# A change to a kernel

A Trainium2 kernel in raw Bass for eight cores. Each change is traced through the code before it is run; then its result is given, and at the end why.

## The inputs

From the reference program:

~~~python
D_MODEL = 1024
BATCH = 8
SEQ = 2048
DEPTH = 1
MIX_WIDTH = D_MODEL
CONV_WIDTH = MIX_WIDTH // 2
CONV_K = 3
RET_WIDTH = MIX_WIDTH - CONV_WIDTH
RET_HEADS = 4
RET_HEAD_DIM = RET_WIDTH // RET_HEADS
RET_CHUNK = 128
ROPE_BASE = 10000.0
N_IN_COLS = 3 * CONV_WIDTH + 4 * RET_WIDTH
D_FF = -(-8 * D_MODEL // (3 * 256)) * 256
DN_ALPHA = float((2 * DEPTH) ** 0.25)
DN_BETA = float((8 * DEPTH) ** -0.25)
LN_EPS = 1e-5
N_MOD = 6
def setup_inputs(seed: int = 0) -> dict:
    key = jax.random.key(seed)
    ks = jax.random.split(key, 16)
    d = D_MODEL
    f32 = jnp.float32
    x = jax.random.normal(ks[0], (BATCH, SEQ, d), f32)
    c = jax.random.normal(ks[1], (BATCH, d), f32)
    ada_w = jax.random.normal(ks[2], (DEPTH, d, N_MOD * d), f32) * d ** -0.5
    ada_b = jax.random.normal(ks[3], (DEPTH, N_MOD * d), f32) * 0.01
    w_in = jax.random.normal(ks[4], (DEPTH, d, N_IN_COLS), f32) * d ** -0.5
    v_lo = 3 * CONV_WIDTH + 2 * RET_WIDTH
    w_in = w_in.at[:, :, v_lo:v_lo + RET_WIDTH].multiply(DN_BETA)
    conv_w = jax.random.normal(ks[5], (DEPTH, CONV_K, CONV_WIDTH), f32) * CONV_K ** -0.5
    w_out = jax.random.normal(ks[6], (DEPTH, MIX_WIDTH, d), f32) * MIX_WIDTH ** -0.5 * DN_BETA
    ln1_g = 1.0 + 0.01 * jax.random.normal(ks[7], (DEPTH, d), f32)
    ln1_b = 0.01 * jax.random.normal(ks[8], (DEPTH, d), f32)
    w_gate = jax.random.normal(ks[9], (DEPTH, d, D_FF), f32) * d ** -0.5
    w_up = jax.random.normal(ks[10], (DEPTH, d, D_FF), f32) * d ** -0.5
    w_down = jax.random.normal(ks[11], (DEPTH, D_FF, d), f32) * D_FF ** -0.5 * DN_BETA
    ln2_g = 1.0 + 0.01 * jax.random.normal(ks[12], (DEPTH, d), f32)
    ln2_b = 0.01 * jax.random.normal(ks[13], (DEPTH, d), f32)
    return {"x": x, "c": c, "ada_w": ada_w, "ada_b": ada_b, "w_in": w_in,
            "conv_w": conv_w, "w_out": w_out, "ln1_g": ln1_g, "ln1_b": ln1_b,
            "w_gate": w_gate, "w_up": w_up, "w_down": w_down,
            "ln2_g": ln2_g, "ln2_b": ln2_b}
~~~

## The kernel

This version passes the check below. Parts that the changes do not touch are left out, as marked.

~~~python
import contextlib
import numpy as np
import ml_dtypes
import concourse.bass as bass
import concourse.mybir as mybir
from concourse.bass_utils import run_bass_kernel_spmd
F32 = mybir.dt.float32
BF16 = mybir.dt.bfloat16
U8 = mybir.dt.uint8
AF = mybir.ActivationFunctionType
ALU = mybir.AluOpType
D = 1024
# ... lines 13 to 23 left out
NIT = 18
class Arena:
# ... lines 26 to 29 left out
    def alloc(self, shape_free, dtype, at=None):
        n = int(np.prod(shape_free)) * {F32: 4, BF16: 2, U8: 1}[dtype]
        if at is None:
# ... lines 33 to 36 left out
        if len(shape_free) > 1:
            names = " ".join("d%d" % i for i in range(len(shape_free)))
            ap = ap.rearrange("p (%s) -> p %s" % (names, names), **{"d%d" % i: int(v) for i, v in enumerate(shape_free)})
        return ap
def fillers():
    F = {n: [[], [], [], []] for n in range(NIT)}
    def x(tb, lo, hi):
        return [("x", 8 * tb + dc) for dc in range(lo, hi)]
    def conv(i):
        return [("c1", i), ("c2", i), ("c3", i)]
    def ada(j):
        return [("ada", j)]
    def out(m):
        return [("out", m, 0), ("out", m, 1)]
    def h2(tb, lo, hi):
        return [("h2", 8 * tb + dc) for dc in range(lo, hi)]
    F[0][0] = conv(4)
    c = conv(5)
# ... lines 55 to 61 stand in the diff
    F[7][3] += x(3, 0, 2)
    F[8] = [x(3, 2, 4), x(3, 4, 6), x(3, 6, 8) + ada(7), [("c1", 12)]]
    F[9] = [[("c2", 12)], [("c1", 13)], [("c3", 12)], [("c2", 13)]]
    F[10] = [[("c1", 14)], [("c3", 13)], [("c2", 14)], [("c1", 15)]]
    F[11] = [[("c3", 14)], [], [("c2", 15)], [("c3", 15)]]
    for n in (12, 13, 14):
        a, b = out(2 * n - 24), out(2 * n - 23)
        F[n] = [[a[0]], [a[1]], [b[0]], [b[1]]]
    a, b = out(6), out(7)
    F[15] = [h2(0, 0, 2), h2(0, 2, 4), [a[0]], [a[1]] + h2(0, 4, 5) + [b[0]] + h2(0, 5, 6) + [b[1]]]
    a, b, c, d = out(8), out(9), out(10), out(11)
# ... lines 73 to 78 stand in the diff
    def gu(gi, fi, b, li=None):
        nonlocal k
        P.append(("gu", k, len(loads) - 1 if li is None else li, gi, fi, b, 0))
        k += 1
    for fi in range(3):
        loads.append((0, fi))
        gu(0, fi, 0)
    for fi in range(3):
        gu(0, fi, 1, fi)
        P.append(("aff", fi))
        P.append(("out", 12 + fi))
    extra = {3: [("out", 15), ("h2", 2, 0)], 4: [("h2", 2, 1), ("h2", 2, 2)], 5: [("h2", 2, 3), ("norm", 15)],
             6: [("h2", 3, 0), ("h2", 3, 1)], 7: [("h2", 3, 2), ("h2", 3, 3)]}
    for fi in range(3, 8):
        loads.append((0, fi))
        gu(0, fi, 0)
        gu(0, fi, 1)
        P.append(("aff", fi))
        P.extend(extra[fi])
    for fi in range(8):
        loads.append((0, fi))
        gu(0, fi, 2)
        P.append(("fold", fi))
        gu(0, fi, 3)
        P.append(("aff", 8 + fi))
    P.extend(("dn", 0, n) for n in range(16))
    for fi in range(7):
        loads.append((1, fi))
        for b in range(4):
            gu(1, fi, b)
            if b == 1:
                P.append(("fold", 8 + fi))
    P.extend(("dn", 1, n) for n in range(16))
    for fi in range(7):
        loads.append((2, fi))
        gu(2, fi, 0)
        P.append(("fold", 15 + fi))
        gu(2, fi, 1)
    for fi in range(7):
        loads.append((2, fi))
        gu(2, fi, 2)
        P.append(("dn", 2, fi))
    P.append(("dn", 2, 7))
    for part in (1, 2):
        for fi in range(7):
            P.append(("gu", k, len(loads) - 7 + fi, 2, fi, 3, part))
            k += 1
            if part == 1 and fi % 2 == 0:
                P.append(("dn", 2, 8 + fi // 2))
            if part == 2 and fi in (2, 5):
                P.append(("dn", 2, 12 + fi // 3))
    P.extend(("dn", 2, n) for n in range(14, 16))
    return P, loads
PART = {0: slice(0, 512), 1: slice(0, 256), 2: slice(256, 512)}
def build(S):
    NT = S // 128
# ... lines 135 to 143 left out
    adabg_d = din("ada_bg", [2, D])
# ... lines 145 to 162 left out
    adaw_v = adaw_d.rearrange("(kc p) n -> p kc n", p=128)
    win_v = win_d.rearrange("(kc p) n -> p kc n", p=128)
    wg_v = wg_d.rearrange("(kc p) n -> p kc n", p=128)
    wu_v = wu_d.rearrange("(kc p) n -> p kc n", p=128)
# ... lines 167 to 188 left out
    G_m = A.alloc([D], F32)
    G_f = A.alloc([D], F32)
# ... lines 191 to 236 left out
    h2T = [A.alloc([8, 512], BF16, at=X0 + 8192 * i if i < 2 else K0 + 8192 * (i - 1)) for i in range(NB)]
    xn3 = [A.alloc([D], F32, at=at) for at in (K0 + 24576, K0 + 28672, H0, H0 + 4096)]
    wgu.append(A.alloc([2, 8, 128], BF16, at=K0 + 32768))
    NW = 4
    wgu += [A.alloc([2, 8, 128], BF16, at=X0 + 4096 * i) for i in range(3)]
    adab = [A.alloc([8, 1024], BF16, at=at) for at in (Y0 + 8192, Y0 - 16384)]
    adal = [A.alloc([8, 512], BF16, at=at) for at in (G0, Y0 - 8192)]
    Cs4 = [A.alloc([512], F32, at=Y0 - 16384 + 2048 * i) for i in range(3)] + [Cs]
    yv4 = [A.alloc([512], F32, at=Y0 - 10240 + 2048 * i) for i in range(3)] + [yv]
    ub4 = [A.alloc([514], F32, at=at) for at in (Y0 - 4096, Y0 + 8192, Y0 + 8192 + 2112)] + [ubuf]
    qk_t = [A.alloc([1024], BF16, at=Y0 + 16384 + 2048 * i) for i in range(4)] + [qk_tm[n % 2] for n in range(4, NT)]
    v_t = [A.alloc([512], BF16, at=G0 + 8192 + 1024 * i) for i in range(4)] + [v_tm[n % 2] for n in range(4, NT)]
    sg_t = [A.alloc([512], F32, at=Y0 + 24576 + 2048 * i) for i in range(4)] + [sg[n % 2] for n in range(4, NT)]
# ... lines 250 to 256 stand in the diff
        "act_sc act_h act_v act_sg act_yT act_cs act_qkT act_u16 act_rn act_x1 act_h2 act_si act_x2 "
        "dve_z dve_mod dve_h dve_ada dve_m2 dve_rb dve_u dve_pm dve_yv dve_yc dve_bn dve_mv dve_u32a "
        "dve_res dve_bn1 dve_mv1 dve_nmr1 dve_lng dve_lnb dve_a dve_dn dve_bn2 dve_mv2 dve_lng2 dve_last "
        "pl_c pl_ve pl_rstd pl_nmr pl_qk pl_yret pl_u32 pl_wout pl_ve1 pl_rstd1 pl_wd pl_ve2 pl_rstd2 pl_lnb2"
    ).split()
    with contextlib.ExitStack() as st:
        s = {k: st.enter_context(nc.semaphore(k)) for k in names}
        d_ada = [s["d_ada%d" % i] for i in range(4)]
        d_win = [s["d_win%d" % i] for i in range(7)]
        d_rope = [s["d_rope%d" % i] for i in range(2)]
        d_xt = [s["d_xt%d" % i] for i in range(2)]
        d_wgu = [s["d_wgu%d" % i] for i in range(NW + 3)]
        d_wd = [s["d_wd%d" % i] for i in range(2)]
        d_out = [s["d_out%d" % i] for i in range(4)]
# ... lines 271 to 279 stand in the diff
        AUXL = list(AUX)
        load_last = [max(k for k in range(len(GU)) if GU[k][0] == i) for i in range(len(LOADS))]
        load_first = [min(k for k in range(len(GU)) if GU[k][0] == i) for i in range(len(LOADS))]
        a_done = {(gi, b, t): max(k for k in range(len(GU)) if GU[k][1] == gi and GU[k][3] == b and PART[GU[k][4]].start <= 128 * t) + 1
                  for gi in range(3) for b in range(4) for t in range(4)}
        def wslot(li):
            return li % NW if li < len(LOADS) - 3 else NW + li - (len(LOADS) - 3)
        def wcount(li):
            return 32 * (li // NW + 1 if li < len(LOADS) - 3 else 1)
        def pair(p):
            return 4 if AUX[p] % 2 == 0 else 6
        @block.tensor
        def _(e):
            def mod_columns(w, bk, col):
                for j in range(4):
                    for kc in range(8):
                        ins = e.matmul(ps[bk][:, col + j:col + j + 1], lhsT=w[:, kc, j * 128:(j + 1) * 128],
                                       rhs=sc_bf[:, kc:kc + 1], start=(kc == 0), stop=(kc == 7))
                ins.then_inc(s["pe_ada"], 1)
            def x_group(dc, bk):
                for t in range(4):
                    ins = e.transpose(ps[bk][:, t * 128:(t + 1) * 128], xblk[:, t, dc * 128:(dc + 1) * 128], identf)
                ins.then_inc(s["pe_x"], 1)
# ... lines 303 to 308 stand in the diff
            def proj_tok(n, j0, done):
                tb, t = divmod(n, 4)
                for kc in range(8):
                    for j in (j0, j0 + 1):
                        ins = e.matmul(ps[j], lhsT=hT[tb % 2][:, kc, t * 128:(t + 1) * 128], rhs=win[:, 3 + j, kc, :],
                                       start=(kc == 0), stop=(kc == 7))
                        if kc == 7:
                            ins.then_inc(done, 1)
            def proj_first(t, j, bk):
                for kc in range(8):
                    ins = e.matmul(ps[bk], lhsT=hT[0][:, kc, t * 128:(t + 1) * 128], rhs=win[:, 3 + j, kc, :],
                                   start=(kc == 0), stop=(kc == 7))
                return ins
            e.wait_ge(s["d_idf"], 16)
            e.wait_ge(s["d_x"], 64)
            for dc in range(7):
                x_group(dc, dc + 1)
            e.wait_ge(s["act_sc"], 1)
            for i, blk in enumerate(ADA_FIRST):
# ... lines 328 to 332 left out
            e.wait_ge(s["act_h"], 4)
            e.wait_ge(s["dve_h"], 4)
# ... lines 335 to 339 left out
                proj_conv(1, cc, 4 + cc).then_inc(s["pe_c2"], 1)
            e.wait_ge(d_win[2], 16)
            for cc in range(4):
                e.wait_ge(s["act_cs"], cc + 1)
                proj_conv(2, cc, cc).then_inc(s["pe_c3"], 1)
            e.wait_ge(d_win[3], 16)
            for t in range(4):
                e.wait_ge(s["dve_u"], t + 1)
                proj_first(t, 0, 4 + t).then_inc(s["pe_qk"], 1)
            e.wait_ge(s["d_x"], 128)
            for dc in range(8):
                if dc < 4:
                    e.wait_ge(s["dve_yc"], dc + 1)
# ... lines 353 to 360 stand in the diff
                    e.wait_ge(s["act_cs"], it[1] + 1)
                if it[0] == "c2":
                    e.wait_ge(s["dve_u"], it[1] + 1)
                if it[0] == "c3":
                    e.wait_ge(s["dve_yc"], it[1] + 1)
                if it[0] == "ada":
                    e.wait_ge(s["dve_ada"], it[1] + 1)
                if it[0] == "out":
                    e.wait_ge(s["dve_res"], 2 * it[1] + it[2] + 1)
                if it[0] == "h2":
                    e.wait_ge(s["act_h2"], it[1] + 1)
            def out_half(m, half, bk):
                tb, t = divmod(m, 4)
                for kc in range(8):
                    ins = e.matmul(ps[bk], lhsT=yT[:, tb, kc, t * 128:(t + 1) * 128], rhs=wout[:, kc, half * 512:(half + 1) * 512],
                                   start=(kc == 0), stop=(kc == 7))
                ins.then_inc(s["pe_out"], 1)
            def h2_group(g, bk):
                tb, dc = divmod(g, 8)
                for t in range(4):
                    ins = e.transpose(ps[bk][:, t * 128:(t + 1) * 128], R[tb * 4 + t][:, dc * 128:(dc + 1) * 128], identf)
# ... lines 382 to 388 stand in the diff
                elif it[0] == "ada":
                    j, blk = it[1], ADA_LATER[it[1]]
                    e.wait_ge(d_ada[j % 2], 16 * (j // 2 + 1))
                    if blk in VEC_COL:
                        mod_columns(adal[j % 2], bk, 0)
                    else:
                        e.wait_ge(s["act_sc"], 2)
                        for kc in range(8):
                            ins = e.matmul(ps[bk], lhsT=sc_bc[:, kc, :], rhs=adal[j % 2][:, kc, :], start=(kc == 0), stop=(kc == 7))
# ... lines 398 to 405 stand in the diff
                elif it[0] == "c3":
                    proj_conv(2, it[1], bk).then_inc(s["pe_c3"], 1)
                elif it[0] == "out":
                    e.wait_ge(s["pl_wout"], 8)
                    e.wait_ge(s["dve_yc"], 4 * (it[1] // 4 + 1))
                    e.wait_ge(s["act_yT"], it[1] + 1)
                    out_half(it[1], it[2], bk)
                elif it[0] == "h2":
                    e.wait_ge(s["act_x1"], 4 * (it[1] // 8 + 1))
                    h2_group(it[1], bk)
            def transpose_qk(n):
                e.wait_ge(s["pl_qk"], 2 * n + 2 if n >= 4 else n + 5)
                if n == 0:
                    e.wait_ge(s["d_idb"], 16)
                    e.wait_ge(s["act_v"], 1)
                if n >= 2:
                    e.wait_ge(s["act_yT"], n - 1)
# ... lines 423 to 430 left out
            def state(n):
# ... lines 432 to 434 left out
                else:
                    e.wait_ge(s["act_rn"], 4 * n)
# ... lines 437 to 440 left out
            def transpose_y(n):
                e.wait_ge(s["pl_yret"], n + 1)
                e.wait_ge(s["dve_pm"], min(n + 2, NT))
                if n == NT - 1:
                    e.wait_ge(s["act_yT"], NT - 1)
# ... lines 446 to 448 left out
            def retention(n):
# ... lines 450 to 452 left out
                else:
                    e.wait_ge(s["act_v"], NT)
                    e.wait_ge(s["act_rn"], 4 * n)
                if n > 0:
                    e.wait_ge(s["act_u16"], n)
                for h in range(4):
                    o = ps[6][:, h * 128:(h + 1) * 128]
                    ins = e.matmul(o, lhsT=Pm[:, h, :], rhs=v_t[n][:, h * 128:(h + 1) * 128], start=True, stop=(n == 0))
                    if n > 0:
                        ins = e.matmul(o, lhsT=qkT[:, h, :], rhs=U16[:, h, :], start=False, stop=True)
                ins.then_inc(s["pe_r"], 1)
            def first_gate(lo, hi):
                e.wait_ge(d_win[6], 16)
                for t in range(lo, hi):
                    e.wait_ge(s["dve_rb"], 4 + t + 1)
                    proj_first(t, 3, t).then_inc(s["pe_vg"], 1)
            for it in FILL[0][0]:
# ... lines 470 to 481 stand in the diff
                before_S, before_qk, before_vg, after = FILL[n]
                transpose_qk(n - 1)
                if n == 1:
                    first_gate(0, 2)
                for it in before_S:
                    fill(it)
                scores(n - 1)
                state(n - 1)
                if n == 1:
                    first_gate(2, 4)
# ... lines 492 to 498 stand in the diff
                    proj_tok(n, 0, s["pe_qk"])
                if n >= 2:
                    transpose_y(n - 2)
                retention(n - 1)
                if n == 1:
                    e.wait_ge(s["act_v"], 4)
                for it in before_vg:
# ... lines 506 to 511 stand in the diff
            def gate_up(k):
                li, gi, fi, b, part = GU[k]
                w, pb, cs = wslot(li), 2 * (k % 2), PART[part]
                ncol = cs.stop - cs.start
                e.wait_ge(d_wgu[w], wcount(li))
                if gi == 0:
                    e.wait_ge(s["act_h2"], 8 * (b + 1))
                if k == 1:
                    e.wait_ge(s["act_sg"], NT)
                if k >= 2:
                    e.wait_ge(s["dve_a"], k - 1)
                for gu in range(2):
                    for kc in range(8):
                        ins = e.matmul(ps[pb + gu][:, 0:ncol], lhsT=wgu[w][:, gu, kc, :], rhs=h2T[b][:, kc, cs],
                                       start=(kc == 0), stop=(kc == 7))
# ... lines 527 to 537 stand in the diff
                if p[0] == "h2":
                    e.wait_ge(s["act_h2"], 8 * p[1] + 2 * p[2] + 2)
                if p[0] == "dn":
                    e.wait_ge(s["dve_dn"], 2 * NT * p[1] + 2 * p[2] + 2)
            def down(gi, n, pb):
                tb, t = divmod(n, 4)
                ng = FF_GROUPS[gi][1] - FF_GROUPS[gi][0]
                e.wait_ge(s["dve_a"], a_done[gi, tb, t])
                e.wait_ge(s["pl_wd"], FF_GROUPS[gi][1])
                for half in range(2):
                    for fi in range(ng):
                        ins = e.matmul(ps[pb + half], lhsT=aT[:, tb, fi, t * 128:(t + 1) * 128],
                                       rhs=wd_s[:, fi, half * 512:(half + 1) * 512], start=(fi == 0), stop=(fi == ng - 1))
# ... lines 551 to 573 left out
            for p in P[3:]:
                if p in AUX:
                    pair_free(AUX[p])
                if p[0] == "gu":
                    gate_up(p[1])
                elif p[0] == "out":
                    e.wait_ge(s["act_yT"], p[1] + 1)
                    out_half(p[1], 0, pair(p))
                    out_half(p[1], 1, pair(p) + 1)
                elif p[0] == "h2":
# ... lines 584 to 586 left out
                elif p[0] == "dn":
                    down(p[1], p[2], pair(p))
        @block.scalar
        def _(e):
            e.wait_ge(s["d_c"], 16)
            e.activation(out=sc_bf, in_=c_s, func=AF.Silu).then_inc(s["act_sc"], 1)
            e.activation(out=sc_bc, in_=c_s.unsqueeze(2).to_broadcast([128, 8, 128]), func=AF.Silu).then_inc(s["act_sc"], 1)
            def h_evac(g, bk):
                tb, dc = divmod(g, 8)
                e.wait_ge(s["pe_x"], g + 1)
                e.activation(out=hT[tb % 2][:, dc, :], in_=ps[bk], func=AF.Identity,
                             bias=modT[:, dc:dc + 1], scale=modT[:, 8 + dc:9 + dc]).then_inc(s["act_h"], 1)
            e.wait_ge(s["dve_mod"], 2)
            for dc in range(4):
                h_evac(dc, dc + 1)
            for cc in range(4):
                e.wait_ge(s["pe_c1"], cc + 1)
                e.activation(out=Cs4[cc], in_=ps[cc], func=AF.Copy).then_inc(s["act_cs"], 1)
# ... lines 605 to 609 left out
            e.wait_ge(s["d_mask"], 48)
            for dc in range(4):
                h_evac(8 + dc, dc)
            def x1_norm(m):
                B = l1[m % 2]
                e.wait_ge(s["dve_nmr1"], m + 1)
                e.activation(out=R[m], in_=R[m], func=AF.Identity, bias=B["nmr"][:, 0:1],
                             scale=B["rstd"][:, 0:1]).then_inc(s["act_x1"], 1)
            def h2_evac(g, bk):
                tb, dc = divmod(g, 8)
                e.wait_ge(s["pe_h2"], g + 1)
                e.activation(out=h2T[tb][:, dc, :], in_=ps[bk], func=AF.Identity,
                             bias=mod2[:, 8 + dc:9 + dc], scale=mod2[:, dc:dc + 1]).then_inc(s["act_h2"], 1)
            def fill(it):
                if it[0] == "x":
                    h_evac(it[1], ring(it))
                elif it[0] == "c1":
                    e.wait_ge(s["pe_c1"], it[1] + 1)
                    e.wait_ge(s["dve_u"], it[1])
                    e.activation(out=Cs, in_=ps[ring(it)], func=AF.Copy).then_inc(s["act_cs"], 1)
                elif it[0] == "h2":
# ... lines 631 to 636 left out
            def norm_heads(n):
                e.wait_ge(s["pl_nmr"], n + 1)
                e.wait_ge(s["pl_yret"], n)
                for h in range(4):
                    e.activation(out=rn[:, h, :], in_=ps[6][:, h * 128:(h + 1) * 128], func=AF.Identity,
                                 bias=nmr[:, h:h + 1], scale=rstd[:, h:h + 1]).then_inc(s["act_rn"], 1)
            def y_evac(n):
                tb, t = divmod(n, 4)
                e.wait_ge(s["pe_try"], n + 1)
                e.activation(out=yT[:, tb, 4:8, t * 128:(t + 1) * 128],
                             in_=psb[5][:, 0:512].rearrange("p (h i) -> p h i", h=4), func=AF.Copy).then_inc(s["act_yT"], 1)
            for it in FILL[0][0]:
                fill(it)
            for t in range(4):
                e.wait_ge(s["pe_vg"], t + 1)
                v_evac(t, (5, 6, 7, 4)[t])
# ... lines 653 to 659 stand in the diff
                        e.wait_ge(s["pe_vg"], 4 + t + 1)
# ... lines 661 to 666 stand in the diff
                e.wait_ge(s["pe_r"], n)
                e.activation(out=U16, in_=U32, func=AF.Copy).then_inc(s["act_u16"], 1)
                if n >= 13:
                    x1_norm(2 * n - 25)
                for it in before_vg:
                    fill(it)
                norm_heads(n - 1)
                if n >= 4:
                    e.wait_ge(s["pe_vg"], 2 * n + 1)
                    v_evac(n, 2)
                    e.wait_ge(s["pe_vg"], 2 * n + 2)
                    if n >= 6:
                        e.wait_ge(s["pl_yret"], n - 1)
                    e.activation(out=sg_t[n], in_=ps[3], func=AF.Silu).then_inc(s["act_sg"], 1)
# ... lines 681 to 691 left out
            x1_norm(6)
            fill(FILL[16][1][2])
            y_evac(NT - 2)
            x1_norm(7)
# ... lines 696 to 699 left out
            x1_norm(8)
# ... lines 701 to 703 left out
            x1_norm(9)
# ... lines 705 to 708 left out
            x1_norm(10)
# ... lines 710 to 715 left out
            for p in P[3:]:
                if p[0] == "gu":
                    silu(p[1])
                elif p[0] == "out":
                    x1_norm(p[1] - 1)
                elif p[0] == "norm":
                    x1_norm(p[1])
                elif p[0] == "h2":
                    h2_evac(8 * p[1] + 2 * p[2], pair(p))
                    h2_evac(8 * p[1] + 2 * p[2] + 1, pair(p) + 1)
                elif p[0] == "dn" and p[1] == 2 and 1 <= p[2] < NT - 1:
                    x2_norm(p[2] - 1)
        @block.vector
        def _(e):
# ... lines 730 to 738 left out
            e.wait_ge(s["d_abT"], 16)
# ... lines 740 to 747 left out
            for dc in range(4, 8):
                e.wait_ge(s["pe_x"], dc + 1)
                e.tensor_scalar(out=hT[0][:, dc, :], in0=ps[(dc + 1) % 8], scalar1=modT[:, 8 + dc:9 + dc],
                                scalar2=modT[:, dc:dc + 1], op0=ALU.mult, op1=ALU.add).then_inc(s["dve_h"], 1)
            def conv_u(i, bk, C, u):
                e.wait_ge(s["act_cs"], i + 1)
                e.wait_ge(s["pe_c2"], i + 1)
                e.tensor_tensor(out=u[:, 2:514], in0=ps[bk], in1=C, op=ALU.mult).then_inc(s["dve_u"], 1)
            def conv_taps(i, u, y):
                cc = i % 4
                e.wait_ge(s["dve_u"], i + 1)
# ... lines 759 to 771 left out
            e.wait_ge(s["d_mask"], 48)
# ... lines 773 to 778 left out
            def rotate(r, n, bk):
# ... lines 780 to 788 left out
                e.tensor_tensor(out=rB[r % 2], in0=src[:, :, ::-1, :], in1=stab, op=ALU.mult).then_inc(s["dve_rb"], 1)
            for t in range(4):
                rotate(t, t, 4 + t)
            for dc in range(4, 8):
                e.wait_ge(s["pe_x"], 8 + dc + 1)
                e.tensor_scalar(out=hT[1][:, dc, :], in0=ps[dc], scalar1=modT[:, 8 + dc:9 + dc],
                                scalar2=modT[:, dc:dc + 1], op0=ALU.mult, op1=ALU.add).then_inc(s["dve_h"], 1)
            def stats(src, B, bn, mvs, n):
                for half in range(2):
                    ins = e.bn_stats(out=B["bn6"][:, half, :], in_=src[:, half * 512:(half + 1) * 512])
                ins.then_inc(bn, 1)
                e.wait_ge(bn, n + 1)
                e.bn_aggr(out=B["mv"], in_=B["bn6"].rearrange("p a b -> p (a b)")).then_inc(mvs, 1)
            def shift_row(n, B, rstds, done):
                e.wait_ge(rstds, n + 1)
                e.scalar_tensor_tensor(out=B["nmr"], in0=B["mv"][:, 0:1], scalar=-1.0, in1=B["rstd"], op0=ALU.mult,
# ... lines 805 to 816 left out
                shift_row(m, l1[m % 2], s["pl_rstd1"], s["dve_nmr1"])
            def gated(places):
                for it in places:
                    if it[0] == "c2":
                        i = it[1]
                        e.wait_ge(s["dve_yv"], 3 * i)
                        e.tensor_tensor(out=ubuf[:, 0:2], in0=halo[:, i % 4, :], in1=zero2, op=ALU.add)
                        conv_u(i, ring(it), Cs, ubuf)
            def fill(it):
                if it[0] == "ada":
                    j, blk = it[1], ADA_LATER[it[1]]
                    e.wait_ge(s["pe_ada"], 4 + j + 1)
                    if blk in VEC_COL:
# ... lines 830 to 837 stand in the diff
                        e.wait_ge(s["dve_ada"], 6)
                        e.wait_ge(s["d_lnT"], 32)
                        e.tensor_tensor(out=mod2[:, 0:8], in0=lnT[:, 0:8], in1=modT[:, 24:32], op=ALU.mult)
                        e.tensor_tensor(out=mod2[:, 8:16], in0=lnT[:, 8:16], in1=modT[:, 24:32], op=ALU.mult).then_inc(s["dve_m2"], 1)
                        e.wait_ge(s["dve_m2"], 1)
                        e.tensor_tensor(out=mod2[:, 8:16], in0=mod2[:, 8:16], in1=modT[:, 16:24], op=ALU.add).then_inc(s["dve_m2"], 1)
                elif it[0] == "c2":
                    i = it[1]
                    e.wait_ge(s["dve_yc"], i)
                    conv_taps(i, ubuf, yv)
                elif it[0] == "c3":
                    conv_out(it[1], ring(it), yv)
                elif it[0] == "out":
# ... lines 851 to 867 left out
            for it in FILL[0][0]:
                gated([it])
# ... lines 870 to 872 left out
            for n in range(1, NT):
                before_S, before_qk, before_vg, after = FILL[n]
                for it in before_S:
                    if it[0] != "c2":
                        fill(it)
                mask(n - 1)
                e.wait_ge(s["pe_T"], n)
                if n > 1:
                    e.wait_ge(s["act_u16"], n - 1)
                e.tensor_tensor(out=U32, in0=ps[6].rearrange("p (h i) -> p h i", h=4), in1=U32, op=ALU.add).then_inc(s["dve_u32a"], 1)
                if n >= 13:
                    shift_row1(2 * n - 25)
                for it in [i for i in before_S if i[0] == "c2"] + before_qk:
                    gated([it])
                    fill(it)
# ... lines 888 to 898 stand in the diff
                    if it[0] != "ada":
                        fill(it)
                for it in after:
                    gated([it])
                    fill(it)
            def glu(k):
                li, gi, fi, b, part = GU[k]
                cs = PART[part]
                ncol = cs.stop - cs.start
                e.wait_ge(s["pe_gu"], 2 * k + 2)
                e.wait_ge(s["act_si"], k + 1)
                e.tensor_tensor(out=aT[:, b, fi, cs], in0=ps[2 * (k % 2) + 1][:, 0:ncol], in1=sgate[k % 4][:, 0:ncol],
                                op=ALU.mult).then_inc(s["dve_a"], 1)
# ... lines 912 to 935 left out
            def affine_x1(n):
                if n == 0:
                    e.wait_ge(s["d_ln"], 32)
# ... lines 939 to 953 left out
            def center_x2(n):
                e.wait_ge(s["dve_mv2"], n + 1)
                if n == 0:
                    e.wait_ge(s["d_ln"], 64)
                    e.wait_ge(s["pl_wd"], NFC)
                if n >= 4:
                    e.wait_ge(d_out[n % 4], 16 * (n // 4))
                e.scalar_tensor_tensor(out=xn3[n % 4], in0=R[n], scalar=l2[n % 2]["mv"][:, 0:1], in1=lng, op0=ALU.subtract,
                                       op1=ALU.mult).then_inc(s["dve_lng2"], 1)
            def center_half(n, half):
                hs = slice(half * 512, (half + 1) * 512)
                e.wait_ge(s["dve_mv2"], n + 1)
                e.wait_ge(d_out[n % 4], 16 * (n // 4))
                e.scalar_tensor_tensor(out=xn3[n % 4][:, hs], in0=R[n][:, hs], scalar=l2[n % 2]["mv"][:, 0:1], in1=lng[:, hs],
                                       op0=ALU.subtract, op1=ALU.mult).then_inc(s["dve_lng2"], 1)
            def finish_half(n, half):
                hs = slice(half * 512, (half + 1) * 512)
                xh = xn3[n % 4][:, hs]
                e.wait_ge(s["pl_rstd2"], n + 1)
# ... lines 973 to 979 stand in the diff
                    residual(p[1], 0, pair(p))
                    residual(p[1], 1, pair(p) + 1)
                    row_stats1(p[1])
                    shift_row1(p[1] - 1)
                elif p[0] == "norm":
                    shift_row(p[1], l1[p[1] % 2], s["pl_rstd1"], s["dve_nmr1"])
                elif p[0] == "aff":
                    affine_x1(p[1])
                elif p[0] == "dn":
                    n = p[2]
                    down_add(p[1], n, pair(p))
                    if p[1] == 2:
                        e.wait_ge(s["dve_dn"], 2 * NT * 2 + 2 * n + 2)
# ... lines 993 to 1000 stand in the diff
                for half in range(2):
                    finish_half(n, half)
        @block.gpsimd
        def _(e):
            def ada_load(w, sem, blk):
                e.dma_start(out=w, in_=adaw_v[:, :, blk * 512:(blk + 1) * 512]).then_inc(sem, 16)
            for i, blk in enumerate(ADA_FIRST):
                e.dma_start(out=adab[i], in_=adaw_v[:, :, blk * 1024:(blk + 1) * 1024]).then_inc(d_ada[2 + i], 16)
            for j in range(7):
                e.dma_start(out=win[:, j, :, :], in_=win_v[:, :, j * 512:(j + 1) * 512]).then_inc(d_win[j], 16)
            e.memset(mone, -1.0)
            e.memset(eps1, LN_EPS)
# ... lines 1013 to 1017 left out
            def qk_add(r, n, c0):
                e.wait_ge(s["dve_rb"], r + 1)
# ... lines 1020 to 1025 left out
            def rstd_row(n, B, mvs, ves, rstds, normed):
# ... lines 1027 to 1029 left out
                e.tensor_tensor(out=B["ve"], in0=B["mv"][:, 1:2], in1=eps1, op=ALU.add).then_inc(ves, 1)
                e.wait_ge(ves, n + 1)
                e.tensor_tensor(out=B["rstd"], in0=B["ve"], in1=mhalf[:, 0:1], op=ALU.pow).then_inc(rstds, 1)
            def wgu_load(i):
                gi, fi = LOADS[i]
                fc = FF_GROUPS[gi][0] + fi
                if i == NW - 1:
                    e.wait_ge(s["act_yT"], NT)
# ... lines 1038 to 1044 left out
            def head_rstd(n):
# ... lines 1046 to 1049 left out
                e.wait_ge(s["act_rn"], 4 * n)
# ... lines 1051 to 1053 left out
            def gate_mul(n):
                e.wait_ge(s["act_rn"], 4 * n + 4)
# ... lines 1056 to 1059 left out
            def fold_out(kc):
                e.wait_ge(s["d_wst"], 16 * (kc + 1))
                e.wait_ge(s["dve_ada"], 2)
                e.tensor_tensor(out=wout[:, kc, :], in0=wstage, in1=G_m, op=ALU.mult).then_inc(s["pl_wout"], 1)
# ... lines 1064 to 1093 left out
            def fold_down(fc):
# ... lines 1095 to 1101 left out
                e.tensor_tensor(out=wd_s[:, fc - FF_GROUPS[gi][0], :], in0=wst3[fc % 2], in1=G_f, op=ALU.mult).then_inc(s["pl_wd"], 1)
# ... lines 1103 to 1109 left out
            for p in P[3:]:
                if p[0] == "gu":
# ... lines 1112 to 1117 left out
                elif p[0] == "dn" and p[1] == 2:
# ... lines 1119 to 1123 left out
        def _(e):
            def x_load(tb):
                for t in range(4):
                    n = tb * 4 + t
                    e.dma_start(out=xblk[:, t, :], in_=x_d[n * 128:(n + 1) * 128, :]).then_inc(s["d_x"], 16)
            def xt_load(m):
                if m >= 2:
                    e.wait_ge(s["dve_res"], 2 * (m - 1))
                e.dma_start(out=xt[m % 2], in_=x_d[m * 128:(m + 1) * 128, :]).then_inc(d_xt[m % 2], 16)
            e.dma_start(out=c_s, in_=c_d).then_inc(s["d_c"], 16)
            e.dma_start(out=identf, in_=identf_d).then_inc(s["d_idf"], 16)
            x_load(0)
            e.dma_start(out=abT, in_=adabT_d).then_inc(s["d_abT"], 16)
            e.dma_start(out=maskT, in_=maskT_d).then_inc(s["d_mask"], 16)
            e.dma_start(out=dec, in_=dec_d).then_inc(s["d_mask"], 16)
            e.dma_start(out=convw.rearrange("p a b -> p (a b)"), in_=convw_d).then_inc(s["d_mask"], 16)
            e.dma_start(out=identb, in_=identb_d).then_inc(s["d_idb"], 16)
            e.dma_start(out=rope[0].rearrange("p a b -> p (a b)"), in_=rope_d[0]).then_inc(d_rope[0], 16)
            e.wait_ge(s["pe_x"], 8)
# ... lines 1143 to 1156 stand in the diff
                if n == 4:
                    e.wait_ge(s["pe_x"], 24)
                    x_load(3)
                if 3 <= n < 11:
                    kc = n - 3
                    e.wait_ge(s["pl_wout"], kc)
                    e.dma_start(out=wstage, in_=wout_d[kc * 128:(kc + 1) * 128, :]).then_inc(s["d_wst"], 16)
                if n == 8:
                    e.wait_ge(s["dve_rb"], 16)
                    e.dma_start(out=rope[1].rearrange("p a b -> p (a b)"), in_=rope_d[3]).then_inc(d_rope[1], 16)
                if n == 11:
                    e.wait_ge(s["pe_vg"], 24)
                    xt_load(0)
                    xt_load(1)
                if n == 13:
                    e.wait_ge(s["pl_wout"], 8)
                    e.wait_ge(s["dve_yc"], NT)
                    e.dma_start(out=lng, in_=ln1g_d.partition_broadcast(128)[:, 0, :]).then_inc(s["d_ln"], 16)
                    e.dma_start(out=lnb, in_=ln1b_d.partition_broadcast(128)[:, 0, :]).then_inc(s["d_ln"], 16)
# ... lines 1176 to 1181 left out
            for fc in range(NFC):
# ... lines 1183 to 1185 left out
                if fc == 10:
                    e.wait_ge(s["dve_lnb"], NT)
                    e.dma_start(out=lng, in_=ln2g_d.partition_broadcast(128)[:, 0, :]).then_inc(s["d_ln"], 16)
                    e.dma_start(out=lnb, in_=ln2b_d.partition_broadcast(128)[:, 0, :]).then_inc(s["d_ln"], 16)
# ... lines 1190 to 1201 left out
    NT = S // 128
# ... lines 1203 to 1222 left out
def make_in_maps(S, x, c, ada_w, ada_b, w_in, conv_w, w_out, ln1_g, ln1_b, w_gate, w_up, w_down, ln2_g, ln2_b):
    B = x.shape[0]
# ... lines 1225 to 1236 left out
    for b in range(B):
# ... lines 1238 to 1242 left out
def kernel(x, c, ada_w, ada_b, w_in, conv_w, w_out, ln1_g, ln1_b, w_gate, w_up, w_down, ln2_g, ln2_b):
    x = np.asarray(x)
    B, S, _ = x.shape
    in_maps = make_in_maps(S, x, c, ada_w, ada_b, w_in, conv_w, w_out, ln1_g, ln1_b, w_gate, w_up, w_down, ln2_g, ln2_b)
    if S not in _NC_CACHE:
        _NC_CACHE[S] = build(S)
    nc = _NC_CACHE[S]
    res = run_bass_kernel_spmd(nc, in_maps, core_ids=list(range(B)))
    return np.stack([np.asarray(r["out"], dtype=np.float32) for r in res.results], axis=0)
~~~

## The check

Each version is built for the chip and then run in the instruction-level simulator with its race detector on. The run must end, and the outputs must be finite and agree with the reference within bounds. A version can fail by a data race, a semaphore race, a deadlock, NaN or inf, wrong values, a read of memory that it has not written, or a refusal by the build. The simulator fills memory that was never written with NaN and refuses most reads of bytes that still belong to an earlier tile. The race detector takes semaphore waits and drains, with what follows from them, as order. Queue order serves between TensorE's matmuls and transposes, except in the row-tile case below; on another engine it does not order a compute instruction's write after an earlier compute instruction's read, whatever the distance. It also counts as data races, when nothing orders them, two engines on one PSUM bank and 32-partition quadrant, reads included; two matmuls from different row tiles of one tiling mode into one bank and quadrant; and two Pool instructions in which different Q7 cores both read or both write the same 16 partitions, the cores being counted from each operand's start partition. A wait on an engine's compute instruction covers its earlier compute instructions. Most reads of SBUF or PSUM bytes last written under another tensor's name are refused, padding included.

## Change 1, to the kernel above

~~~diff
--- before.py
+++ after.py
@@ -55,7 +55,7 @@
     F[1] = [[], [], [c[0]], [c[1]] + ada(0) + [c[2]]]
     for n in (2, 3):
         c = conv(4 + n)
-        F[n] = [[c[0]], x(2, 4 * n - 8, 4 * n - 6), [c[1]] + x(2, 4 * n - 6, 4 * n - 4), ada(n - 1) + [c[2]]]
+        F[n] = [[c[0]] + x(2, 4 * n - 8, 4 * n - 7), x(2, 4 * n - 7, 4 * n - 5), [c[1]] + x(2, 4 * n - 5, 4 * n - 4), ada(n - 1) + [c[2]]]
     for n in (4, 5, 6, 7):
         c = conv(4 + n)
         F[n] = [[c[0]], [], [c[1]] + ada(n - 1), [c[2]]]
@@ -73,6 +73,18 @@
     F[16] = [[a[0]], h2(0, 6, 7) + [a[1]] + h2(0, 7, 8), [b[0]], [b[1]] + h2(1, 0, 1)]
     F[17] = [h2(1, 1, 2) + [c[0]] + h2(1, 2, 3), [c[1]] + h2(1, 3, 5), h2(1, 5, 6) + [d[0]] + h2(1, 6, 8) + [d[1]], []]
     return F
+def filler_banks(items):
+    B = {("x", 16 + dc): dc % 4 for dc in range(8)}
+    B.update({("x", 24 + dc): dc for dc in range(4)})
+    B["c1", 4] = 0
+    B.update({("h2", g): (2, 3, 2, 3, 0, 1, 2, 3)[g] for g in range(8)})
+    B.update({("h2", 8 + g): (6, 6, 6, 6, 5, 6, 5, 6)[g] for g in range(8)})
+    k = 0
+    for it in items:
+        if it not in B:
+            B[it] = (4, 7)[k % 2]
+            k += 1
+    return B
 def ffn_order():
     P, loads = [], []
     k = 0
@@ -250,7 +262,7 @@
     ps = [nc.alloc_psum_tensor("ps%d" % i, [128, 512], F32).ap() for i in range(8)]
     psb = [p.bitcast(BF16) for p in ps]
     names = (
-        "d_c d_abT d_idf d_idb d_lnT d_gates d_mask d_x d_rope0 d_rope1 d_wst d_ln "
+        "d_c d_abT d_idf d_idb d_lnT d_gate0 d_gate1 d_mask d_x d_rope0 d_rope1 d_wst d_ln "
         "d_xt0 d_xt1 d_wgu0 d_wgu1 d_wgu2 d_wgu3 d_wgu4 d_wgu5 d_wgu6 d_out0 d_out1 d_out2 d_out3 d_wd0 d_wd1 "
         "d_ada0 d_ada1 d_ada2 d_ada3 d_win0 d_win1 d_win2 d_win3 d_win4 d_win5 d_win6 "
         "pe_ada pe_x pe_qk pe_vg pe_c1 pe_c2 pe_c3 pe_trqk pe_S pe_r pe_T pe_try pe_out pe_h2 pe_gu pe_dn "
@@ -271,9 +283,14 @@
         block = st.enter_context(nc.Block())
         FILL = fillers()
         ITEMS = [it for n in range(NIT) for place in FILL[n] for it in place]
-        POS = {it: i for i, it in enumerate(ITEMS)}
+        BANK = filler_banks(ITEMS)
+        LAST = {}
+        PREV = {}
+        for it in ITEMS:
+            PREV[it] = LAST.get(BANK[it], ("none",))
+            LAST[BANK[it]] = it
         def ring(it):
-            return (4, 7)[POS[it] % 2]
+            return BANK[it]
         P, LOADS = ffn_order()
         GU = [p[2:] for p in P if p[0] == "gu"]
         AUX = {p: i for i, p in enumerate(q for q in P if q[0] in ("out", "h2", "dn"))}
@@ -303,6 +320,8 @@
             def proj_conv(j, i, bk):
                 tb, cc = divmod(i, 4)
                 for kc in range(8):
+                    if j == 0 and i == 4 and kc == 4:
+                        e.wait_ge(s["dve_h"], 8)
                     ins = e.matmul(ps[bk], lhsT=win[:, j, kc, cc * 128:(cc + 1) * 128], rhs=hT[tb % 2][:, kc, :],
                                    start=(kc == 0), stop=(kc == 7))
                 return ins
@@ -353,8 +372,7 @@
                 else:
                     e.wait_ge(s["dve_rb"], dc - 3)
                 x_group(dc, dc)
-            def ring_free(i):
-                it = ITEMS[i - 2] if i >= 2 else ("none",)
+            def left(it):
                 if it[0] == "x":
                     e.wait_ge(s["act_h"], it[1] - 7)
                 if it[0] == "c1":
@@ -382,7 +400,23 @@
                 ins.then_inc(s["pe_h2"], 1)
             def fill(it):
                 bk = ring(it)
-                ring_free(POS[it])
+                left(PREV[it])
+                if it in (("x", 16), ("x", 17), ("x", 18), ("x", 19)):
+                    e.wait_ge(s["act_sg"], it[1] - 15)
+                if it in (("x", 24), ("x", 25)):
+                    e.wait_ge(s["dve_rb"], 16)
+                if it in (("x", 26), ("x", 27)):
+                    e.wait_ge(s["act_sg"], 8)
+                if it in (("h2", 0), ("h2", 1)):
+                    e.wait_ge(s["act_sg"], NT - 1)
+                if it in (("h2", 4), ("h2", 5)):
+                    e.wait_ge(s["dve_rb"], 2 * NT)
+                if it in (("h2", 6), ("h2", 7)):
+                    e.wait_ge(s["act_sg"], NT)
+                if it == ("h2", 8):
+                    e.wait_ge(s["act_rn"], 4 * NT)
+                if it == ("h2", 12):
+                    e.wait_ge(s["act_yT"], NT)
                 if it[0] == "x":
                     e.wait_ge(s["d_x"], 64 * (it[1] // 8 + 1))
                     x_group(it[1] % 8, bk)
@@ -398,8 +432,6 @@
                         ins.then_inc(s["pe_ada"], 1)
                 elif it[0] == "c1":
                     e.wait_ge(s["act_h"], 8 * (it[1] // 4))
-                    if it[1] == 4:
-                        e.wait_ge(s["dve_h"], 8)
                     proj_conv(0, it[1], bk).then_inc(s["pe_c1"], 1)
                 elif it[0] == "c2":
                     proj_conv(1, it[1], bk).then_inc(s["pe_c2"], 1)
@@ -470,12 +502,12 @@
                 fill(it)
             e.wait_ge(d_win[4], 16)
             for t in range(4):
+                if t == 0:
+                    e.wait_ge(s["act_cs"], 5)
                 proj_first(t, 1, t).then_inc(s["pe_qk"], 1)
             e.wait_ge(d_win[5], 16)
             for t in range(4):
                 if t == 2:
-                    e.wait_ge(s["dve_u"], 5)
-                if t == 3:
                     e.wait_ge(s["dve_yc"], 5)
                 proj_first(t, 2, (5, 6, 7, 4)[t]).then_inc(s["pe_vg"], 1)
             for n in range(1, NT):
@@ -492,7 +524,7 @@
                 for it in before_qk:
                     fill(it)
                 if n >= 4:
-                    e.wait_ge(s["act_h"], 8 * (n // 4))
+                    e.wait_ge(s["act_h"], {4: 16, 8: 18}.get(n, 8 * (n // 4)))
                     e.wait_ge(s["dve_rb"], 2 * n)
                     if n == 4:
                         e.wait_ge(s["act_sg"], 4)
@@ -506,6 +538,10 @@
                     fill(it)
                 if n >= 4:
                     e.wait_ge(s["act_sg"], n)
+                    if n == 8:
+                        e.wait_ge(s["act_h"], 20)
+                    if n == NT - 1:
+                        e.wait_ge(s["act_h2"], 4)
                     proj_tok(n, 2, s["pe_vg"])
                 for it in after:
                     fill(it)
@@ -527,11 +563,11 @@
                     ins.then_inc(s["pe_gu"], 1)
             def pair_free(a):
                 if a == 0:
-                    ring_free(len(ITEMS))
-                    ring_free(len(ITEMS) + 1)
-                    e.wait_ge(s["act_yT"], NT)
+                    left(LAST[4])
+                    left(LAST[5])
                 if a == 1:
-                    e.wait_ge(s["act_rn"], 4 * NT)
+                    left(LAST[6])
+                    left(LAST[7])
                 p = AUXL[a - 2] if a >= 2 else ("none",)
                 if p[0] == "out":
                     e.wait_ge(s["dve_res"], 2 * p[1] + 2)
@@ -653,7 +689,7 @@
             for n in range(1, NT):
                 before_S, before_qk, before_vg, after = FILL[n]
                 qk_evac(n - 1)
-                if n >= 13:
+                if 13 <= n < 15:
                     x1_norm(2 * n - 26)
                 if n == 1:
                     for t in range(4):
@@ -661,6 +697,8 @@
                         e.activation(out=sg_t[t], in_=ps[t], func=AF.Silu).then_inc(s["act_sg"], 1)
                 for it in before_S + before_qk:
                     fill(it)
+                if n == 15:
+                    x1_norm(4)
                 if n >= 2:
                     y_evac(n - 2)
                 e.wait_ge(s["pl_u32"], n)
@@ -830,8 +868,8 @@
                         mod_add(blk, ps[ring(it)][:, 0:4], s["dve_ada"])
                     else:
                         G, half = (G_m, blk - 4) if blk < 6 else (G_f, blk - 10)
-                        if j == 0:
-                            e.wait_ge(s["d_gates"], 32)
+                        if j in (0, 6):
+                            e.wait_ge(s["d_gate%d" % (j // 6)], 16)
                         hs = slice(half * 512, (half + 1) * 512)
                         e.tensor_tensor(out=G[:, hs], in0=ps[ring(it)], in1=G[:, hs], op=ALU.add).then_inc(s["dve_ada"], 1)
                     if j == 5:
@@ -888,11 +926,12 @@
                 head_stats(n - 1)
                 if n >= 4:
                     rotate(2 * n, n, 0)
+                gated(before_vg)
+                if n >= 4:
                     rotate(2 * n + 1, n, 1)
                 for it in before_vg:
                     if it[0] == "ada":
                         fill(it)
-                gated(before_vg)
                 if 12 <= n < 15:
                     shift_row1(2 * n - 24)
                 for it in before_vg:
@@ -973,7 +1012,8 @@
                 e.wait_ge(s["dve_lng2"], n + 1 if n < NT - 1 else NT + half)
                 e.scalar_tensor_tensor(out=xh, in0=xh, scalar=l2[n % 2]["rstd"][:, 0:1], in1=lnb[:, hs],
                                        op0=ALU.mult, op1=ALU.add).then_inc(s["dve_last"], 1)
-            for p in P[3:]:
+            centre = None
+            for i, p in enumerate(P[3:]):
                 if p[0] == "gu":
                     glu(p[1])
                 elif p[0] == "out":
@@ -993,8 +1033,10 @@
                         if n >= 2:
                             e.wait_ge(s["pl_ve2"], n - 1)
                         stats(R[n], l2[n % 2], s["dve_bn2"], s["dve_mv2"], n)
-                        if n < NT - 1:
-                            center_x2(n)
+                        centre = n
+                if centre is not None and centre < NT - 1 and (p[0] == "gu" or P[i + 4][0] == "dn"):
+                    center_x2(centre)
+                    centre = None
             center_half(NT - 1, 0)
             center_half(NT - 1, 1)
             for n in (NT - 2, NT - 1):
@@ -1143,14 +1185,14 @@
             e.wait_ge(d_win[2], 16)
             x_load(1)
             e.wait_ge(d_win[5], 16)
+            e.dma_start(out=G_m, in_=adabg_d[0:1, :].partition_broadcast(128)[:, 0, :]).then_inc(s["d_gate0"], 16)
             e.dma_start(out=rope[1].rearrange("p a b -> p (a b)"), in_=rope_d[1]).then_inc(d_rope[1], 16)
-            e.dma_start(out=G_m, in_=adabg_d[0:1, :].partition_broadcast(128)[:, 0, :]).then_inc(s["d_gates"], 16)
-            e.dma_start(out=G_f, in_=adabg_d[1:2, :].partition_broadcast(128)[:, 0, :]).then_inc(s["d_gates"], 16)
             e.dma_start(out=lnT[:, 0:8], in_=ln1gT_d).then_inc(s["d_lnT"], 16)
             e.dma_start(out=lnT[:, 8:16], in_=ln1bT_d).then_inc(s["d_lnT"], 16)
             e.wait_ge(s["pe_x"], 16)
             e.wait_ge(d_win[6], 16)
             x_load(2)
+            e.dma_start(out=G_f, in_=adabg_d[1:2, :].partition_broadcast(128)[:, 0, :]).then_inc(s["d_gate1"], 16)
             e.wait_ge(s["dve_rb"], 8)
             e.dma_start(out=rope[0].rearrange("p a b -> p (a b)"), in_=rope_d[2]).then_inc(d_rope[0], 16)
             for n in range(3, NT):
~~~

### Trace

1. Hunks in order.
   - `fillers`: for n=2,3 the x items move from places (qk 2, vg 2) to (S 1, qk 2, vg 1).
   - `filler_banks`: a fixed bank per item, where the ring alternated 4 and 7 before.
   - Names: `d_gates` becomes `d_gate0` and `d_gate1`.
   - `BANK`, `PREV` and `LAST` replace `POS`.
   - `proj_conv`: the `dve_h` 8 wait moves to kc 4 of c1 4.
   - `left` replaces `ring_free`, with extra bank waits in PE `fill`.
   - `act_cs` 5 is added before the first k projection, and `dve_u` 5 is dropped.
   - `act_h` is 16 at n=4 and 18 at n=8, with 20 before `proj_tok(n, 2)`; `act_h2` 4 is added at n=15.
   - `pair_free` uses `LAST`.
   - Scalar: `x1_norm(4)` moves.
   - Vector: gate waits, `gated(before_vg)` between the rotates, delayed `center_x2`.
   - Sync: DMA order and semaphores.

2. Items for n=2. c=conv(6), x(2,0,1), x(2,1,3), x(2,3,4): groups 16, 17, 18, 19 in places S, qk, qk, vg. For n=3, x(2,4,5), x(2,5,7), x(2,7,8) give 20, 21, 22, 23. All eight groups appear once, in order, so `pe_x` counts stay g+1. Banks: 16→0, 17→1, 18→2, 19→3, 20→0, and so on. x 24..27→0..3; x 28..31 go to the (4,7) alternation.

3. x 16 into bank 0 at n=2 before `scores(1)`. Earlier users of bank 0: c1 4, the k projection t=0, then `first_gate(0, 2)` into banks 0 and 1 and `first_gate(2, 4)` into 2 and 3, read by Scalar `Silu` of `ps[t]` with `act_sg`. The fill waits `act_sg` >= 1 for 16, 2 for 17, 3 for 18, 4 for 19. `it[1] - 15` gives these values. For 20, `PREV` is x 16, so `left` waits `act_h` >= 13.

4. Does `act_h` count hold? Scalar's `h_evac` runs for dc 0..3 of blocks 0 and 1, so `act_h` is 8 after both; DVE does the other halves (`dve_h` 8). Block 2 group 16 is then the 9th Scalar evacuation, so group g gives g-7: 9. `left` for x 16 waits 16-7=9. Correct. Full block 2 gives 16, block 3 gives 24.

5. Does any other access hit banks 0..3 during n=2,3? Scores and qk transposes use banks in left-out lines. `rotate(2n, n, 0)` and `rotate(2n+1, n, 1)` use banks 0 and 1 for n>=4; `v_evac(n, 2)` and `ps[3]` use 2 and 3. `transpose_y` uses `psb[5]`, retention and state use 6. `proj_tok(n, 0)` writes banks 0 and 1 from n=4. It must follow the evacuation of x 20 and 21 and, for `proj_tok(4, 2)`, of 22 and 23. The `act_h` 16 wait at n=4 covers all. `act_sg` 4 is still there.

6. Block 3: x(3,0,2) at F[7][3], groups 24 and 25 to banks 0 and 1, after `proj_tok(7, 2)`. The wait is `dve_rb` >= 16. `rotate` increments `dve_rb` once per r; r = 0..7 cover n<4 (q and k), and n=4..7 give r=8..15, so 16 after rotate(15). It covers the reads of banks 0 and 1, if the rotate's earlier instructions read them and the last comes after. Groups 26 and 27 at F[8][0] wait `act_sg` 8: `sg_t` for n=7 done, and v_evac(7) precedes it on Scalar. `proj_tok(8, 0)` then writes 0 and 1: needs 24 and 25 evacuated, `act_h` 17 and 18. `{8: 18}` gives this. But hT block 2 is what n=8 reads, and block 3 writes hT[1]: block 2 has `act_h` 16 <= 18. `proj_tok(8, 2)` waits `act_h` 20 for 26 and 27. Correct.

7. Deadlock there? F[8][0] is x 26, 27 in PE fill; Scalar reaches them in `before_S + before_qk` at n=8. `act_h` 18 needs `h_evac(24)` in Scalar `after` of n=7, presumably in left-out lines, following the n=7 Silu. PE waits at x 24 for `dve_rb` 16, from `rotate(15, 7, 1)` on Vector at n=7, which needs `pe_qk` of n=7, already issued. Does rotate(2n+1) wait behind something new? That is `gated(before_vg)`, step 8.
   - Then x 28..31 in banks 4/7. F[8][1]=x 28, 29; F[8][2]=x 30, 31, ada 7. For n=8 `act_h` 18 no longer forces anything on these.
   - hT[1] overwritten by block 3 while block 1 tokens (n=4..7) are read: h_evac(24) waits `pe_x` 25, from a transpose after `proj_tok(7, 2)` on PE. c1/c2/c3 7 are in F[3], so those reads come earlier. A wait on a PE instruction covers earlier ones.
   - hT[0] overwritten by block 2, group 16 at n=2: earlier readers are block 0 projections, the last being `first_gate` at n=1, issued before x 16. Closed by PE order and `pe_x`.

8. Vector order at n>=4: `rotate(2n,n,0)`, `gated(before_vg)`, `rotate(2n+1,n,1)`. PE needs `dve_rb` for what? `proj_tok` before_qk waits `dve_rb` 2n, done at n-1. For n=4..7 before_vg is c2 followed by ada(n-1). PE fills c2 after retention(n-1), which needs `pl_*` and `act_rn`. `conv_u` waits `act_cs`, `pe_c2`. Retention(n-1) waits `dve_pm`, `dve_u32a` and `act_u16`. None needs `rotate(2n+1)`. PE `transpose_y(n-2)` waits `dve_pm` >= n, from mask(n-1), before. Pool order is left out: `qk_add(2n+1)` follows `dve_rb`, and head_rstd(n-1) might come after qk_add of n on Pool.
   - Does PE's c2 fill need head_rstd(n-1)? The fill's `left(PREV)` waits follow the bank's predecessor. For c2 at n=4: items c1 8 at place 0, c2 at 2, ada 3 and c3. Predecessors need `act_cs`, `dve_yc` or `dve_ada` from before. Scalar's `c1` copy is in before_S, earlier than norm_heads. No dependence on Pool for it.

9. `gated` for c2 waits `dve_yv` >= 3i and writes ubuf; previously it ran after the rotate and the ada fill. Ada in before_vg now has gated before it: PE order is c2 then ada, so c2 reads no ada. ada(n-1)'s predecessor in its bank is not the c2 of the same place unless the ring steps fall so; k alternates, so c2's neighbour ada takes the other bank. Its `left` might wait `dve_u` for the item two back. Vector runs gated before ada fill, no cycle. At n=8, place 2 is x 30, x 31, ada 7, with no c2. At n=10, [c2 14]; n=9, [c3 12]: gated does nothing. n=11, c2 15.
   - For n=9: c2 12 at S, c1 13 at qk. Unchanged.

10. Alternation and `PREV` across c1 4 in bank 0. `PREV` by bank: x 16's predecessor is c1 4, wait `act_cs` 5. The k projection t=0 writes bank 0 after c1 4: `act_cs` 5 added. c2 4 and c3 4 take banks 4 and 7. c2 4 at bank 4 follows q projection t=0 in bank 4 (read by rotate(0)). x groups 8..15 use `x_group(dc, dc)` in banks 0..7: dc 4 waits `dve_rb` 1, then banks 4 and 7 hold x groups 12 and 15, read by DVE's `hT[1]` evacuations (`dve_h` up to 8). Before the change `c1 4` waited `dve_h` 8. Now it waits at kc==4, between matmuls of c1 4, so before c2 4 issues. `dve_h` 8 covers all of 4..7. c1 4 itself writes bank 0: x group 8 in bank 0 is read by Scalar h_evac(8,0) and `act_h` 8 is waited. hT[1] chunks 0..3 come from Scalar, `act_h` 8; chunks 4..7 by `dve_h`. Closed.

11. `proj_first(t, 2, (5,6,7,4)[t])`: t=2 writes bank 7 and t=3 bank 4. k=0 → c2 4 in bank 4, k=1 → c3 4 in bank 7. t=2 now waits `dve_yc` 5, which follows the read of c3 4 in bank 7 and, by Vector order, `dve_u` 5 for c2 4 in bank 4. Both closed. t=0,1 write banks 5 and 6, last read by `dve_h` 8.
   - Next ring item at n=1: F[1][2]=c1 5 → k=2, bank 4, predecessor c2 4. But v t=3 sits in bank 4, and v t=2 in bank 7; PE waits `act_v` 4 before `before_vg` at n==1. Closed.

12. Gate loads. ADA fill j==0 waits `d_gate0` 16, j==6 waits `d_gate1` 16. Which j are gates? `mod_add` for VEC_COL blocks else G. `fold_out` waits `dve_ada` 2, so j 0 and 1 are blk 4, 5 (G_m). `dve_m2` waits `dve_ada` 6 at j==5, so j 2..5 are vectors and 6, 7 are blk 10, 11. j 6 in the else branch requires this; if 6 were a vector, the wait would be missed. The d_lnT code in j 5 reads modT[24:32] and [16:24], consistent with j 2..5 being the four vector blocks.

13. G_f's DMA, now after `x_load(2)`, which waits `pe_x` 16 and `d_win[6]`. G_f is allocated at 190 with no printed alias; later write is safe and ada 6 is at F[7][2]. The wait at j=6 covers j=7 by Vector order. No other use of `d_gates` is printed. Does x_load(2) need pe_x 16, and n==4 needs pe_x 24 for x_load(3)? Groups to 23 are at F[3]. Fine. The x 16 fill at n=2 waits `d_x` 192.

14. h2 banks. Items h2 0..3 →2,3,2,3 with F[15][0]=h2 0,1, F[15][1]=h2 2,3, F[15][3]= h2 4 (bank 0), h2 5 (bank 1); F[16]: h2 6→2, h2 7→3, h2 8→6; F[17]: 9→6, 10→6, 11→6, 12→5, 13→6, 14→5, 15→6.
   - h2 0, 1 wait `act_sg` 15: Silu n=14 done, bank 2's v_evac earlier. `PREV` of h2 0 is x 26 in bank 2. Good.
   - `proj_tok(15, 2)` writes 2 and 3 after `act_h2` 4: h2 2, 3 evacuated. h2 4, 5 wait `dve_rb` 32, rotate(31,15,1). h2 6, 7 wait `act_sg` 16.
   - h2 8 in bank 6 at F[16][3], after retention(15): `act_rn` 64 covers norm_heads(15). Does DVE `head_stats(15)` also read bank 6? `pl_rstd` and norm_heads follow it. U32 add reads bank 6 earlier.
   - h2 12 in bank 5 waits `act_yT` 16: y_evac(15). Is transpose_y(15) before h2 12 on PE? Scalar's `y_evac(NT-2)` occurs after FILL[16][1][2]; the rest is left out, as is the PE tail. `transpose_y` also uses bank 5 after any h2 in it only if misplaced, but the `act_yT` wait would then deadlock; those lines are left out.

15. Possible cycle at n=15: Scalar order is qk_evac(14), before_S+before_qk (h2 0..3), x1_norm(4), y_evac(13), pl_u32, and so on. PE at n=15: h2 0 waits `act_x1` 4: x1_norm(0..3) done at n=13, 14 (2n-26=0, 2; 2n-25=1, 3). Good. x1_norm(4) waits `dve_nmr1` 5: shift_row1(2n-24)=4 at n=14 on Vector (12<=n<15). Good. x1_norm(5) follows in the loop (2n-25=5). Order 4, 5 is kept.
   - Vector at n=15: `rotate(30,15,0)`, gated, `rotate(31)` and out fills; h2 items are not Vector work. `act_h2` 4 needs only Scalar's h2 evacuations before retention's Silu, so PE at `proj_tok(15,2)` clears.
   - h2 2 `PREV` is h2 0 in bank 2: `left` waits `act_h2` 1. h2T[0] at X0 aliases xblk or hT; earlier h2 evacuations ran at the same n, and the items themselves have not moved from F[15].

16. Timing of x1_norm(4) later than h2 fills: R[4] readers later use `act_x1` 8. h2 8 waits `act_x1` 8: x1_norm(7) comes in the tail, after y_evac(NT-2), unchanged order.
   - h2 evacuation in the `ring(it)` bank on Scalar: `fill` for h2 is left out (lines 631 on), but uses some bank expression; h2 8's `fill` in the tail calls fill(...). `ring(it)` was the only bank lookup.

17. pair_free(0): pair 4/5. `left(LAST[4])`, `left(LAST[5])`; LAST[5] = h2 14 → `act_h2` 15, which implies h2 12 and the earlier `act_yT` 16. pair_free(1): banks 6 and 7; LAST[6] = h2 15 → `act_h2` 16; LAST[7] is an out item or so. `act_rn` 64 is implied by h2 8. For LAST[4] and LAST[7], out items → `dve_res`.
   - gate_up(0) uses banks 0, 1 and waits `act_h2` 8, so h2 4 and 5 are evacuated. gate_up(1) uses 2, 3: `act_sg` 16, and h2 6, 7 by `act_h2` 8 in gate_up with gi 0. Good. The `P[:3]` handling is left out.

18. `center_x2` delay. `enumerate(P[3:])`, so `P[i + 4]` is the successor. For dn 2 n, `centre = n`; same pass: if next is a dn, centre immediately; else at the following gu. After dn 2 13 (part 2, fi 5): gu fi 6 follows, centres 13; dn 14: P[i+4] is dn 15, so centres 14 at once. dn 15: `centre < NT - 1` is false and short-circuits before P[i+4], which would be out of range. Then center_half.
   - dn 2 6 is followed by dn 7: centres 6 at once; 7 followed by gu: centred at the gu. A gu always separates two dn's otherwise. `p[0] == "gu"` with centre None is guarded. `fold` entries after gu: gu precedes dn, no loss.
   - finish lines are in Pool or Vector; Scalar's x2_norm(p[2]-1) waits left-out semaphores. Does a cycle arise? center n waits `dve_mv2`, `d_out` of n-4. Vector at the gu runs `glu(k)` first, which waits `act_si` k+1 from Scalar's silu(k). Scalar order: dn n → x2_norm(n-1), then gu → silu. x2_norm(n-1) needs centre n-1, which Vector did at the gu between dn n-1 and dn n. Good: dn 7 → x2_norm(6), centred already. dn 8 → x2_norm(7), centred at gu after 7. No cycle.
   - `stats(R[n], l2[n%2])` for n+1 uses the other buffer; n+2 waits `pl_ve2`, and mv is read by center n earlier on Vector, with `bn_aggr` writing l2's mv again at n+2. The old wait `pl_ve2` n-1 covers Pool only. Center n's read of mv precedes the n+2 write on the same Vector queue; the detector wants an order. `stats` n+2 on Vector waits bn semaphores; center n signals `dve_lng2`.

19. Is that last read ordered? Previously center n came straight after stats n, and between it and `bn_aggr` n+2 lay `wait dve_mv2`-type self-waits: stats n+1's `wait_ge(bn, n+2)` follows center n on the queue, and "a wait on an engine's compute instruction covers its earlier compute instructions", so bn n+2's completion covers center n. Now center n still precedes stats n+1 (it runs at the gu before dn n+1, or at once). Same cover. R[n] read is ordered with x2 likewise.

20. x 16's `left` and DVE rotate on banks 0, 1 for n<4: `rotate(t, t, 4+t)` is q; k rotates read banks 0..3 (t), r=4..7. `first_gate` waits `dve_rb` 4+t+1 before writing, then `act_sg`. Closed. `{16}` at n=4: x 20, 21 `left` handled. x 24's `PREV` is x 20.

21. Weighing. The new bank users are each met by an evacuation wait. The riskiest is `proj_tok(8, 0)` over x 24, 25, closed by `{4: 16, 8: 18}`; but hT readers at n=12 keep `act_h` 24, and c1 12 waits `act_h` 24. What remains is in left-out tail and Pool lines. Forecast: it passes.

Verdict before the run: it passes the check (chance of passing: 77 in 100).

### Result

The version passed the check. It also gave the right result on a Trainium2 chip.

## Why change 1 passed

A near version failed with a data race:

~~~text
PsumBankConflict: PSUM bank conflict (core 0): PE WRITE(ps4) and the earlier DVE READ(ps4) both use PSUM bank 4, partitions 0-31, and nothing orders them: the earlier instruction is DVE instruction #45 and engine PE is only synchronized with DVE instructions through #44.
[cut]
~~~

From that version to this one:

~~~diff
--- before.py
+++ after.py
@@ -77,4 +77,5 @@
     B = {("x", 16 + dc): dc % 4 for dc in range(8)}
     B.update({("x", 24 + dc): dc for dc in range(4)})
+    B["c1", 4] = 0
     B.update({("h2", g): (2, 3, 2, 3, 0, 1, 2, 3)[g] for g in range(8)})
     B.update({("h2", 8 + g): (6, 6, 6, 6, 5, 6, 5, 6)[g] for g in range(8)})
@@ -502,10 +503,10 @@
             e.wait_ge(d_win[4], 16)
             for t in range(4):
+                if t == 0:
+                    e.wait_ge(s["act_cs"], 5)
                 proj_first(t, 1, t).then_inc(s["pe_qk"], 1)
             e.wait_ge(d_win[5], 16)
             for t in range(4):
                 if t == 2:
-                    e.wait_ge(s["dve_u"], 5)
-                if t == 3:
                     e.wait_ge(s["dve_yc"], 5)
                 proj_first(t, 2, (5, 6, 7, 4)[t]).then_inc(s["pe_vg"], 1)
~~~

The easiest place to break was c1 4, the filler issued right after x groups 8 to 15 filled all eight banks through `x_group(dc, dc)`. This change moves its `dve_h` wait to `kc == 4`, so matmuls kc 0 to 3 write with only `act_h` 8 behind them.

`B["c1", 4] = 0` keeps that sound. Bank 0 held x group 8, read by Scalar's `h_evac(8 + dc, dc)`, and `act_h` 8 covers that read. Afterwards `e.wait_ge(s["act_cs"], 5)` holds the next write of bank 0, `proj_first(0, 1, 0)`, behind Scalar's copy of c1 4.

Without the entry, c1 4 is the first alternating item and takes bank 4. That bank held x group 12, read by DVE's `hT[1]` evacuation at dc 4, which only `dve_h` covers. The message fits: PE WRITE(ps4) against DVE READ(ps4) #45, with PE synchronized through #44. Likely #44 is the end of the fourth rotate, which `x_group` dc 7 awaited through `dve_rb` 4, and #45 the first evacuation after it.

The rule comes from the check and the message: two engines on one bank and quadrant need an order. The Trainium skill's PSUM page reports such collisions as hardware errors; no chip run of the near version is shown.

The trace in hindsight. Step 10 decided it: it placed c1 4 in bank 0 and closed that with `act_h` 8, and it saw that the `dve_h` 8 wait at kc 4 still precedes c2 4 in bank 4. Step 11 closes the later v writes into banks 7 and 4.

Step 3 is false where it says "`left` waits `act_h` >= 13": `it[1] - 7` for x 16 is 9, as step 4 then computes.

Steps 8, 14 and 17 lean on left-out Pool and tail lines, step 12 on an inferred block order, and step 13 on no printed alias for `G_f`. For this version the pass settles those doubts, including a deadlock over `act_yT` or the delayed `center_x2`.

To carry over. When a wait is moved into the middle of a matmul chain, check which engine last read the chain's output bank, because the first matmul already writes it: a wait placed for the operand may also have been guarding the bank.
